# A change to a kernel

A Trainium2 kernel in raw Bass. Each change is traced through the code before it is run; then its result is given, and at the end why.

## The inputs

From the reference program:

~~~python
D_MODEL = 2048
BATCH = 1
SEQ = 256
DEPTH = 1
MIX_WIDTH = D_MODEL
POOL_WIDTH = MIX_WIDTH // 2
POOL_WINDOWS = (2, 4, 8, 16)
POOL_GROUP = POOL_WIDTH // len(POOL_WINDOWS)
ATTN_WIDTH = MIX_WIDTH - POOL_WIDTH
HEAD_DIM = 128
N_HEADS = ATTN_WIDTH // HEAD_DIM
DILATED_PATTERNS = ((128, 1), (512, 4), (2048, 16))
MAX_WINDOW = max(w for w, _ in DILATED_PATTERNS)
Q_BLOCK = 128
IN_WIDTH = POOL_WIDTH + 3 * ATTN_WIDTH
D_FF = 4 * D_MODEL
NORM_EPS = 1e-6
N_MEM = 256
D_MIX = D_MODEL
D_DELTA = D_MIX // 2
D_CONV = D_MIX - D_DELTA
DN_HEADS = 8
DN_HEAD_DIM = D_DELTA // DN_HEADS
DN_CONV_W = 4
DN_CHUNK = 64
CF_CONV_W = 31
XA_HEADS = 4
XA_HEAD_DIM = D_MODEL // XA_HEADS
D_FF_2 = 4 * D_MODEL
EPS = 1e-6
D_IN = 4 * D_DELTA + 2 * DN_HEADS + 2 * D_CONV
_drawn_inputs = setup_inputs
def setup_inputs(seed=0):
    out = dict(first_inputs(seed))
    for name, value in second_inputs(seed + 1).items():
        if name != "x":
            out[name + "_2"] = value
    return out
def setup_inputs(seed=0):
    import zlib
    import numpy as np
    out = dict(_drawn_inputs(seed))
    spreads = {}
    factors = {'norm_mix_g_2': 3.596,
     'dn_norm_g_2': 8.0,
     'cf_dw_b_2': 3.221,
     'cf_ln_g_2': 20.3,
     'cf_ln_b_2': 23.556,
     'norm_xa_g_2': 8.0,
     'norm_mem_g_2': 8.0,
     'norm_mlp_g_2': 12.62,
     'norm_final_g_2': 22.649}
    for name, (base, spread) in spreads.items():
        noise = np.random.default_rng([zlib.crc32(name.encode()), seed]).standard_normal(out[name].shape)
        drawn = base * np.exp(spread * noise) if base else spread * noise
        out[name] = __import__('jax').numpy.asarray(drawn.astype(out[name].dtype))
    for name, factor in factors.items():
        out[name] = (out[name] * factor).astype(out[name].dtype)
    return out
~~~

## The kernel

This version passes the check below. Parts that the changes do not touch are left out, as marked.

~~~python
from contextlib import ExitStack
import numpy as np
import concourse.bass as bass
from concourse import mybir
F32 = mybir.dt.float32
F32R = mybir.dt.float32r
ACT = mybir.ActivationFunctionType
ALU = mybir.AluOpType
AX_X = mybir.AxisListType.X
P = 128
T = 256
TT = T // P
D = 2048
KT = D // P
FF = 4 * D
HALF = FF // 2
HK = HALF // P
EPS = 1e-6
COLS = 1024
BANK = 512
STEP = 2
# ... lines 22 to 24 left out
SIDE = 32
HEADS = 8
HD = 128
CHUNK = 64
# ... lines 29 to 33 left out
XHEADS = 4
XHD = D // XHEADS
XDT = XHD // P
# ... lines 37 to 42 left out
    same = (i[:, None] // CHUNK) == (i[None, :] // CHUNK)
# ... lines 44 to 72 left out
        self.eng, self.sem, self.n = eng, sem, 0
# ... lines 74 to 78 left out
def build(nc, x, mem, vectors, squares, alibi, pool_avg, w_in, pool_w, pool_scale, w_out, w_up, w_down,
          final_g, w_in2, a_log, dt_bias, w_out2, wq, wk, wv, wo, w1, w2, final_g2, out):
    ctx = ExitStack()
    with ctx:
        def sem(name):
            return ctx.enter_context(nc.semaphore(name))
# ... lines 85 to 87 left out
        def at(name, shape, where, dtype=F32):
            return nc.alloc_sbuf_tensor_at(name, shape, dtype, offset=base + int(where * KB))
        X = at("residual", [P, TT, D], 0)
        HHI = at("stationary_hi", [P, KT, T], 16, F32R)
        HLO = at("stationary_lo", [P, KT, T], 32, F32R)
# ... lines 93 to 151 left out
        rden = small("rden", [P, 2, 2])
# ... lines 153 to 175 left out
        XT = units_at("inverse_t", 3)
# ... lines 177 to 180 left out
        KBG = at("k_beta_decayed", [P, TT, HEADS, HD], slot(0))
        U = at("u", [P, TT, HEADS, HD], slot(5))
        WT = at("w_t", [P, HEADS, T], slot(7))
# ... lines 184 to 220 left out
        KV = at("kv", [P, 4, TT, COLS], slot(1))
        V_0, K_0, K_1, V_1 = (KV[:, n] for n in range(4))
        KXT = at("kx_t", [P, KT, T], slot(8))
        QX = at("qx", [P, TT, D], slot(5))
        QXT = at("qx_t", [P, KT, T], slot(2))
        PX = at("probs", [P, 2, TT, T], slot(7))
        PXT = at("xprobs_t", [P, 2, TT, T], slot(7) + 4)
        ps = ctx.enter_context(nc.psum_tensor("ps", [P, 8, BANK], F32))
# ... lines 229 to 264 left out
        ht_hi = sem("ht_hi")
        ht_lo = sem("ht_lo")
# ... lines 267 to 320 left out
        kbg_ready = sem("kbg_ready")
# ... lines 322 to 346 left out
        c_sq_summed = sem("c_sq_summed")
        c_var = sem("c_var")
        c_rstd = sem("c_rstd")
        c_diag = sem("c_diag")
        c_spread = sem("c_spread")
        uw_done = sem("uw_done")
        uw_ready = sem("uw_ready")
        state_ready = sem("state_ready")
        sd_ready = sem("sd_ready")
        ws_done = sem("ws_done")
        vn_ready = sem("vn_ready")
        qs_ready = sem("qs_ready")
# ... lines 359 to 369 left out
        kx_ready = sem("kx_ready")
        xscored = sem("xscored")
        xmax = sem("xmax")
# ... lines 373 to 380 stand in the diff
        S_MLP, P_MLP = S_OUT + 2 * PS, P_OUT + 2
        HALF_STEPS = 4 * PS + 2 * (HK // STEP)
        HALF_PASSES = 6
# ... lines 384 to 396 left out
        (H_IN, H_OUT, H_MLP, H_IN2, H_MEM, H_OUT2, H_XQ, H_XO, H_MLP2) = range(9)
# ... lines 398 to 429 left out
        def wait_used(eng, name):
# ... lines 431 to 444 left out
            else:
                h, half = name
                eng.wait_ge(ht_hi, KT * h + KT // 2 * (half + 1))
                eng.wait_ge(ht_lo, KT * h + KT // 2 * (half + 1))
# ... lines 449 to 472 left out
            tokens = [i for i in ALL if i not in BY_POOL.get(name, ())]
            move(eng, name, tokens, hidden_landed, moved(name)[0] - 64 * len(tokens))
        def move_by_pool(eng, name):
# ... lines 476 to 482 stand in the diff
        def gain(k):
            return VEC[:, k // P, k % P:k % P + 1]
        def rstd_of(n, t):
# ... lines 486 to 500 left out
        def _(sp):
# ... lines 502 to 507 left out
            def load_pass(s0, w, c0, first=0, behind=None, move=None):
                for k in range(PS):
                    load(s0 + k, blocks(w)[(first + k) % PS, :, :, c0:c0 + COLS])
                    if k == behind:
                        move()
            def load_x(n, first, end):
                cols = slice(first * P, end * P)
                sp.dma_start(X[:, :, cols], x.rearrange("(t p) d -> p t d", p=P)[:, :, cols]).then_inc(x_landed[n], 16)
            def load_mlp(m, s0, p_m, h, up, down):
                rows = down.rearrange("(h s j p) n -> h s p j n", h=2, j=STEP, p=P)
                for half in range(2):
                    h0, p0, q0 = s0 + half * HALF_STEPS, p_m + half * HALF_PASSES, 8 * m + 4 * half
                    for p in range(4):
                        c0 = half * HALF + p * COLS
                        for k in range(PS):
                            load(h0 + p * PS + k, blocks(up)[k, :, :, c0:c0 + COLS])
# ... lines 524 to 527 left out
                    for d in range(2):
                        for k in range(HK // STEP):
                            load(h0 + 4 * PS + d * (HK // STEP) + k, rows[half, k, :, :, d * COLS:(d + 1) * COLS])
# ... lines 531 to 586 left out
        def _(pool):
# ... lines 588 to 596 left out
            def root(n, width, power=None, times=None):
                cols = slice(TT * n, TT * n + TT)
# ... lines 599 to 648 left out
            move_by_pool(pool, "mm0")
            move_by_pool(pool, "mm1")
            move_by_pool(pool, "gl")
            pool.wait_ge(ht_hi, KT * (H_MEM + 1))
            pool.wait_ge(ht_lo, KT * (H_MEM + 1))
            pool.memset(CIN31[:, :, 0:DW - 1], 0.0).then_inc(pad31_ready, 1)
            pool.wait_ge(uw_done, 2)
            pool.wait_ge(exps_ready, 1)
            for n in range(1, T // CHUNK - 1):
                pool.wait_ge(state_ready, n)
                pool.tensor_tensor(SD[:], ST[:], egl[:, n, :].unsqueeze(2).broadcast_to([P, HEADS, HD]), ALU.mult).then_inc(sd_ready, 1)
            pool.wait_ge(osq_ready, 1)
            own.mark(pool.tensor_scalar(osum[:], osum[:], 1.0 / HD, EPS, ALU.mult, ALU.add))
# ... lines 662 to 681 left out
            for t in range(TT):
                col = slice(TT * N_F2 + t, TT * N_F2 + t + 1)
# ... lines 684 to 693 left out
        def _(pe):
# ... lines 695 to 702 left out
            def turn8(src, half, group):
                turn_tiles(src, KT // 2 * half, KT // 2 * (half + 1), group)
# ... lines 705 to 711 left out
            def stationary(h, k=KT):
                pe.wait_ge(ht_hi, KT * h + k)
                pe.wait_ge(ht_lo, KT * h + k)
# ... lines 715 to 741 left out
            def as_it_comes(s, t):
                for j in range(STEP):
                    k = STEP * s + j
                    xh = HHI[:, k, t * P:(t + 1) * P]
                    xl = HLO[:, k, t * P:(t + 1) * P]
                    if t == 0:
                        pe.wait_ge(ht_hi, k + 1)
# ... lines 749 to 754 left out
                    if t == 0:
                        pe.wait_ge(ht_lo, k + 1)
# ... lines 757 to 795 left out
            def mlp(m, s_m, p_m, h):
                pe.wait_ge(ht_lo, KT * h + KT // 2)
# ... lines 798 to 822 left out
            def during_wq_in(k, j):
# ... lines 824 to 826 left out
                elif (k, j) == (6, 0):
                    pe.wait_ge(ht_lo, KT * H_IN + KT)
# ... lines 829 to 831 left out
                elif (k, j) == (2, 0):
                    pe.wait_ge(x_landed[0], 32)
                    pe.wait_ge(ht_lo, KT * H_IN + KT // 2)
# ... lines 835 to 912 left out
            pe.wait_ge(ht_lo, KT * H_OUT + KT // 2)
# ... lines 914 to 928 left out
            def during_q(k, j):
                if (k, j) == (PS - 2, 0):
                    stationary(H_IN2)
                    pe.wait_ge(ba_split, 2)
                    for f in range(KT):
                        if f:
                            pe.matmul(ps[0:NBA, 4, 0:T], BAW[:, f, 0:NBA], HLO[:, f, :], start=False, stop=False)
                        last = pe.matmul(ps[0:2 * NBA, 4, 0:T], BAW[:, f, :], HHI[:, f, :], start=f == 0, stop=f == KT - 1)
                        if f == 0:
                            pe.matmul(ps[0:NBA, 4, 0:T], BAW[:, f, 0:NBA], HLO[:, f, :], start=False, stop=False)
# ... lines 939 to 944 left out
            def during_k(k, j):
                if (k, j) == (5, 0):
# ... lines 947 to 952 left out
                    for n in range(T // CHUNK):
                        r = CHUNK * (n % 2)
                        last = pe.matmul(ps[:, n % 2, 32 + n // 2 * HEADS:32 + (n // 2 + 1) * HEADS], ONES[r:r + CHUNK, :],
                                         gate[r:r + CHUNK, n // 2, :], start=True, stop=True)
# ... lines 957 to 966 left out
            def during_ga(k, j):
# ... lines 968 to 986 left out
                elif k == 6:
                    pe.wait_ge(qk2_ready, 3)
                    for n in range(U16):
                        for r in (0, CHUNK):
                            u = (n + r // CHUNK * HEADS) % U16
                            t, h = u // HEADS, u % HEADS
                            tokens = slice(t * P + r, t * P + r + CHUNK)
                            last = pe.matmul(ps[r:r + CHUNK, 4 + u // 4, (u % 4) * P:(u % 4 + 1) * P],
# ... lines 995 to 1010 left out
            def during_wk0(k, j):
                if j:
                    return
                if k == 4:
                    pe.wait_ge(v_ready, 1)
                    for u in range(U16):
                        t, h = u // HEADS, u % HEADS
                        last = pe.matmul(ps[:, 4 + u // 4, (u % 4) * P:(u % 4 + 1) * P], XT[:, u, :], VTOK[:, t, h * HD:(h + 1) * HD], start=True, stop=True)
                    last.then_inc(uw_done, 1)
                elif k == 5:
                    pe.wait_ge(uw_ready, 1)
# ... lines 1022 to 1029 stand in the diff
                    return
                n = k // 2
                t, r = n // 2, CHUNK * (n % 2)
                rows = slice(r, r + CHUNK)
                if k == 0:
                    return
                if k % 2 == 0:
# ... lines 1037 to 1040 left out
                    other = slice(CHUNK - r, P - r)
                    for h in range(HEADS):
                        tokens = slice(t * P + r, t * P + r + CHUNK)
                        pe.matmul(ps[rows, 4 + h // 4, (h % 4) * P:(h % 4 + 1) * P], WT[:, h, tokens], ST[:, h, :], start=True, stop=True)
                        last = pe.matmul(ps[other, 6 + h // 4, (h % 4) * P:(h % 4 + 1) * P], QT2[:, h, tokens], ST[:, h, :], start=True, stop=True)
                    last.then_inc(ws_done, 1)
                else:
                    pe.wait_ge(kdec_ready, 1)
                    if n == 0:
                        pe.wait_ge(uw_ready, 2)
# ... lines 1051 to 1053 left out
                    if n + 1 < T // CHUNK:
                        for h in range(HEADS):
                            last = pe.matmul(ps[:, 4 + h // 4, (h % 4) * P:(h % 4 + 1) * P], KTOK[rows, t, h * HD:(h + 1) * HD], U[rows, t, h, :], start=True, stop=True)
# ... lines 1057 to 1061 left out
            def during_wv1(k, j):
                if (k, j) == (6, 0):
                    left(P_KV + 2)
                    pe.wait_ge(o_final, TT)
                    turn8(lambda k, t: O[:, t, k, :], 0, 1)
# ... lines 1067 to 1083 left out
            pe.wait_ge(ht_lo, KT * H_IN2 + KT // 2)
# ... lines 1085 to 1103 left out
            pe.wait_ge(ht_lo, KT * H_OUT2 + KT // 2)
            gemm_pass(S_OUT2, P_OUT2, during_out0, H_OUT2)
            gemm_pass(S_OUT2 + PS, P_OUT2 + 1)
            pe.wait_ge(ht_lo, KT * H_XQ + KT // 2)
            gemm_pass(S_Q, P_Q, None, H_XQ)
            def xscores(h, b0):
                for q in range(TT):
                    for d in range(XDT):
                        last = pe.matmul(ps[:, b0 + h % 2, q * T:(q + 1) * T], QXT[:, XDT * h + d, q * P:(q + 1) * P],
# ... lines 1113 to 1133 stand in the diff
                    left(P_Q)
                    turn_rows(lambda c, t: QX[:, t, c * P:(c + 1) * P], 1, kx_turned)
                elif k == 3:
# ... lines 1137 to 1145 left out
            def during_wo0(k, j):
                if (k, j) == (0, 1):
                    left(P_Q + 1)
                    turn_rows(lambda c, t: QX[:, t, COLS + c * P:COLS + (c + 1) * P], 0, kx_turned)
# ... lines 1150 to 1153 left out
                elif (k, j) == (2, 0):
                    xturn(2, 0)
                    xturn(3, 0)
# ... lines 1157 to 1162 stand in the diff
            gemm_pass(S_O + PS, P_O + 1)
            mlp(1, S_MLP2, P_MLP2, H_MLP2)
            last_two_steps(S_END - 2)
        @block.scalar
        def _(act):
            own = Own(act, act_own)
            def split_next(s):
# ... lines 1170 to 1175 left out
                act.activation(WHI[:, s % NSPLIT], RAW[:, s % NRAW], ACT.Copy).then_inc(hi_ready, 1)
# ... lines 1177 to 1179 left out
            def split_turned(h, g, half, group):
                split_tiles(h, g, KT // 2 * half, KT // 2 * (half + 1), group)
            def split_tiles(h, g, first, end, group):
                for k in range(first, end):
                    act.wait_ge(turned, TURNED[h] + k // 2 + 1)
                    v = ps[:, 4 * group + (k % 8) // 2, (k % 2) * T:(k % 2 + 1) * T]
                    if g is None:
                        act.activation(HHI[:, k, :], v, ACT.Copy).then_inc(ht_hi, 1)
                    else:
                        act.activation(HHI[:, k, :], v, ACT.Copy, scale=gain(g(k))).then_inc(ht_hi, 1)
            def split_blocks(h, g0, half):
                wait_landed(act, (h, half))
                for m in range(KT // 2):
                    k = KT // 2 * half + m
                    act.activation(HHI[:, k, :].rearrange("p (j r) -> p j r", r=SIDE),
                                   blocks_of((h, half))[1][:, :, :, m, :].rearrange("p t i r -> p (t i) r"), ACT.Copy, scale=gain(g0 + k)).then_inc(ht_hi, 1)
            def left(s_end, p, t, dst, func=ACT.Copy, norm=None):
# ... lines 1197 to 1209 left out
            def mlp(m, s_m, p_m, norm, h, g_of):
                for half in range(2):
                    s0, p0, q0 = s_m + half * HALF_STEPS, p_m + half * HALF_PASSES, 8 * m + 4 * half
                    def hidden_hi(p):
                        act.wait_ge(hidden_squared, q0 + p + 1)
                        for t in range(TT):
                            act.activation(AHI[:, 8 * p:8 * p + 8, t * P:(t + 1) * P].rearrange("p m (i r) -> p m i r", r=SIDE),
                                           RS[:, t].rearrange("p i m r -> p m i r"), ACT.Copy).then_inc(at_hi, 1)
# ... lines 1218 to 1239 left out
            def turned_probs(h):
# ... lines 1241 to 1244 left out
                act.activation(PT1[:, s, :], ps[:, 2 + s, 0:NS], ACT.Copy).then_inc(pt_ready, 1)
            act.dma_start(X[:, :, 0:T], x.rearrange("(t p) d -> p t d", p=P)[:, :, 0:T]).then_inc(x_landed[0], 16)
            act.wait_ge(halves_ready, 1)
            act.activation(table_warm[:], halves[:, 0:1], ACT.Copy)
            act.wait_ge(vec_ready, 1)
            split_tiles(H_IN, lambda k: G_IN + k, 0, STEP, 1)
            act.wait_ge(first_landed, 16)
            act.activation(WHI[:, 0, 0], RAW[:, 0, 0], ACT.Copy).then_inc(first_hi, 1)
            act.wait_ge(raw_landed[0], 16)
            act.activation(WHI[:, 0, 1], RAW[:, 0, 1], ACT.Copy).then_inc(hi_ready, 1)
            split_tiles(H_IN, lambda k: G_IN + k, STEP, 2 * STEP, 1)
            for n in range(4):
                for k in range(PS):
# ... lines 1258 to 1268 left out
                    elif n in (1, 2) and k == 5:
                        wait_landed(act, ("aq", "ak")[n - 1])
                        act.activation((QT, KTT)[n - 1][:].rearrange("p h (j r) -> p h j r", r=SIDE),
                                       RS_U[:].rearrange("p t i m r -> p m (t i) r"), ACT.Copy).then_inc((qt_ready, kt_ready)[n - 1], 1)
# ... lines 1273 to 1287 left out
            for n in range(2):
                for k in range(PS):
                    if n > 0 or k >= AHEAD:
                        split_next(S_OUT + n * PS + k)
                    if (n, k) == (0, 2):
                        act.wait_ge(pooled, 1)
                        act.activation(DT[:].rearrange("p h t -> p (h t)"), ps[:, 4:8, :].rearrange("p b n -> p (b n)"), ACT.Copy).then_inc(pooled_ready, 1)
# ... lines 1295 to 1306 left out
            act.activation(BAW[:, :, 0:NBA], BARAW[:], ACT.Copy).then_inc(ba_split, 1)
            flat_low = ps[:, 0:4, :].rearrange("p b n -> p (b n)")
            flat_high = ps[:, 4:8, :].rearrange("p b n -> p (b n)")
            def conv_load(n):
# ... lines 1311 to 1314 left out
                act.activation(CIN[:, :, CONV - 1:].rearrange("p c (j r) -> p c j r", r=SIDE), RS[:].rearrange("p t i m r -> p m (t i) r"), ACT.Copy).then_inc(cin_ready, 1)
# ... lines 1316 to 1318 left out
            def back_store(n, dst):
                wait_landed(act, ("bq", None, "bv")[n])
                act.activation(dst[:, 0, :].rearrange("p (h i c) -> p h i c", h=HEADS, c=SIDE),
                               (RS_BQ, None, RS_BV)[n][:, :, 0].rearrange("p i h c -> p h i c"), ACT.Copy).then_inc(sec0, 1)
            def conv_store(dst, group):
                act.wait_ge(conv_back, 1)
                act.activation(dst[:, 0, :], ps[:, 4 * group:4 * group + 2, :].rearrange("p b n -> p (b n)"), ACT.Copy).then_inc(sec0, 1)
# ... lines 1326 to 1341 left out
            for k in range(PS):
# ... lines 1343 to 1354 left out
                elif k == 5:
                    act.wait_ge(gate_summed, 1)
                    act.activation(egl[:].rearrange("p (t b) h -> p b t h", b=2), ps[:, 0:2, 32:48].rearrange("p b (t h) -> p b t h", h=HEADS), ACT.Exp)
                    act.activation(gcs[:].rearrange("p t h -> p (t h)"), ps[:, 0, 0:U16], ACT.Copy).then_inc(gcs_ready, 1)
# ... lines 1359 to 1365 left out
            for k in range(PS):
# ... lines 1367 to 1371 left out
                elif k in (4, 5):
                    if k == 4:
                        act.wait_ge(rows_ready, 1)
                        act.activation(GROWS[0:U16, :], ps[0:U16, 4, 0:P], ACT.Copy).then_inc(diag_ready, 1)
# ... lines 1376 to 1394 left out
            for k in range(PS):
# ... lines 1396 to 1399 left out
                if k in (2, 3, 4):
                    act.wait_ge(qk2_turned, k - 1)
                    dst = (QT2, KT2[:], KBT)[k - 2]
                    act.activation(dst.rearrange("p h t -> p (h t)"), flat_high, ACT.Copy).then_inc(qk2_ready, 1)
# ... lines 1404 to 1408 left out
            def split_memory(n):
                for k in MEMORY_TILES[n]:
# ... lines 1411 to 1413 left out
                    act.activation(HHI[:, k, :].rearrange("p (j r) -> p j r", r=SIDE), RS_M[2 * k // KT][:, :, :, k % (KT // 2), :].rearrange("p t i r -> p (t i) r"),
                                   ACT.Copy, scale=gain(G_MEM + k)).then_inc(ht_hi, 1)
            for k in range(PS):
# ... lines 1417 to 1419 left out
                elif k == LEVELS:
                    act.wait_ge(w_done, k - 1)
                    act.wait_ge(xw_done, k - 2)
                    act.activation(WL[:], of_level(4), ACT.Copy).then_inc(inv_a, 1)
                    act.wait_ge(inv_done, 1)
                    act.wait_ge(inv_b, 1)
                    for r in (0, CHUNK):
                        rows, cols = slice(r, r + SIDE), slice(r + SIDE, r + CHUNK)
                        last = act.activation(XT[rows, 0:PAIRS, cols], of_level(6)[rows],
                                              ACT.Copy, scale=-1.0)
                    last.then_inc(inv_a, 1)
                split_memory(k)
            for k in range(PS):
# ... lines 1433 to 1438 left out
                elif k == 2:
                    wait_landed(act, "gl")
                    act.wait_ge(pad31_ready, 1)
                    act.activation(CIN31[:, :, DW - 1:].rearrange("p c (j r) -> p c j r", r=SIDE), RS_U[:].rearrange("p t i m r -> p m (t i) r"), ACT.Copy).then_inc(c31_in, 1)
                elif k == 3:
                    act.wait_ge(c31_in, 1)
                    act.wait_ge(bke_ready, 1)
                    for t in range(TT):
                        for h in range(HEADS):
                            last = act.activation(KBG[:, t, h, :], KTOK[:, t, h * HD:(h + 1) * HD], ACT.Copy, scale=bke[:, t, h:h + 1])
                    last.then_inc(kbg_ready, 1)
                elif k == 4:
                    act.wait_ge(uw_done, 1)
                    act.activation(U[:].rearrange("p t h d -> p (t h d)"), flat_high, ACT.Copy).then_inc(uw_ready, 1)
                elif k == 5:
                    act.wait_ge(uw_done, 2)
                    act.activation(WT[:].rearrange("p h t -> p (h t)"), flat_high, ACT.Copy).then_inc(uw_ready, 1)
                elif k == 6:
                    act.wait_ge(kbg_ready, 1)
                    act.wait_ge(exps_ready, 1)
                    for t in range(TT):
                        for h in range(HEADS):
                            v = KTOK[:, t, h * HD:(h + 1) * HD]
                            last = act.activation(v, v, ACT.Copy, scale=kd[:, t, h:h + 1])
                    last.then_inc(kdec_ready, 1)
            for k in range(PS):
# ... lines 1465 to 1468 left out
                if k == 1:
                    act.wait_ge(state_done, 1)
                    act.activation(ST[:], ps[:, 4:6, :].rearrange("p b (h d) -> p (b h) d", d=HD), ACT.Copy).then_inc(state_ready, 1)
                elif k == 3:
                    act.wait_ge(attn_done, 1)
                    act.activation(O[0:CHUNK, 0], ps[0:CHUNK, 6:8, :].rearrange("p b (h d) -> p (b h) d", d=HD), ACT.Copy).then_inc(qs_ready, 1)
                elif k % 2 == 0 and k:
                    n = k // 2
                    t, rows = n // 2, slice(CHUNK * (n % 2), CHUNK * (n % 2) + CHUNK)
                    other = slice(CHUNK - rows.start, P - rows.start)
                    act.wait_ge(ws_done, n)
                    act.activation(O[rows, t], ps[other, 6:8, :].rearrange("p b (h d) -> p (b h) d", d=HD), ACT.Copy).then_inc(qs_ready, 1)
            for k in range(PS):
# ... lines 1482 to 1494 left out
                if k in (5, 6):
                    t = k - 5
                    for h in range(HEADS):
                        u = t * HEADS + h
                        last = act.activation(O[:, t, h, :], O[:, t, h, :], ACT.Copy, scale=orst[:, u:u + 1])
                    last.then_inc(o_final, 1)
            for k in range(PS):
                split_next(S_KV + 3 * PS + k)
                if k == 0:
                    for t in range(TT):
                        left(S_KV + 3 * PS, P_KV + 2, t, V_0[:, t, :])
                elif k == 6:
                    split_turned(H_OUT2, lambda k: G_DN, 0, 1)
            for k in range(PS):
                split_next(S_OUT2 + k)
                if k == 0:
                    left(S_OUT2, P_KV + 3, 0, V_1[:, 0, :])
# ... lines 1512 to 1515 left out
                elif k in (3, 4):
                    act.wait_ge(c_final, k - 2)
                    for c in range(4 * k - 12, 4 * k - 8):
                        act.activation(CS[:, c, :], COUT31[:, c, :], ACT.Silu, scale=dw_vec(1, c), bias=dw_vec(2, c)).then_inc(cs_ready, 1)
                        act.wait_ge(cs_ready, c + 1)
                        act.activation(HHI[:, HEADS + c, :], CS[:, c, :], ACT.Copy).then_inc(ht_hi, 1)
            for k in range(PS):
                split_next(S_OUT2 + PS + k)
                if k in (1, 3):
                    n = (k - 1) // 2
                    wait_landed(act, ("xk0", "xk1")[n])
                    act.activation(KXT[:, 8 * n:8 * n + 8, :].rearrange("p h (j r) -> p h j r", r=SIDE),
                                   (RS_XQ, RS_U)[n][:].rearrange("p t i m r -> p m (t i) r"), ACT.Copy).then_inc(kx_ready, 1)
                elif k == 6:
                    split_blocks(H_XQ, G_XQ, 0)
            def xprobs_of(h, b0):
                s = h % 2
                act.wait_ge(xmax, h + 1)
                if h >= 2:
                    act.wait_ge(xturned, h - 1)
                for q in range(TT):
# ... lines 1537 to 1552 stand in the diff
                    split_next(S_Q + n * PS + k)
                    if (n, k) == (0, 1):
                        act.wait_ge(out1, P_OUT2 + 2)
                        squares_of(X, N_XQ, XQ_JUNK)
                    elif (n, k) == (0, 3):
                        split_blocks(H_XQ, G_XQ, 1)
                    elif (n, k) == (1, 0):
                        left(S_Q + PS, P_Q, 0, QX[:, 0, 0:COLS], norm=N_XQ)
                    elif (n, k) == (1, 2):
                        act.wait_ge(kx_turned, 1)
                        act.activation(QXT[:, 0:8, :].rearrange("p k t -> p (k t)"), flat_high, ACT.Copy).then_inc(kx_ready, 1)
                    elif (n, k) == (1, 4):
                        xprobs_of(0, 4)
                        xprobs_of(1, 4)
# ... lines 1567 to 1577 stand in the diff
                for k in range(PS):
                    if n > 0 or k >= AHEAD:
                        split_next(S_O + n * PS + k)
                    if (n, k) == (0, 1):
                        xprobs_of(2, 0)
                        xprobs_of(3, 0)
                    elif (n, k) == (0, 2):
# ... lines 1585 to 1592 stand in the diff
            mlp(1, S_MLP2, P_MLP2, N_MLP2, H_MLP2, G_MLP2)
            def square_last(t, c):
                act.wait_ge(last_added, 2 * t + c + 1)
                act.activation(ps[:, 2 * t + c, :], X[:, t, COLS + c * BANK:COLS + (c + 1) * BANK], ACT.Square,
                               accum_out=ss_last[:, t, c:c + 1]).then_inc(last_sq, 1)
            def scale_early(t, c):
# ... lines 1599 to 1601 left out
                act.activation(v, v, ACT.Copy, scale=rstd_of(N_F2, t)).then_inc(early_final, 1)
# ... lines 1603 to 1613 left out
        def _(dve):
            own = Own(dve, dve_own)
            def split_next(s):
# ... lines 1617 to 1620 left out
                dve.tensor_tensor(WLO[:, s % NRAW], RAW[:, s % NRAW], WHI[:, s % NSPLIT].bitcast(F32), ALU.subtract).then_inc(lo_ready, 1)
            def split_turned(h, g, half, group):
                split_tiles(h, g, KT // 2 * half, KT // 2 * (half + 1), group)
            def split_tiles(h, g, first, end, group):
                for k in range(first, end):
                    dve.wait_ge(ht_hi, KT * h + k // 2 * 2 + 2)
                    v = ps[:, 4 * group + (k % 8) // 2, (k % 2) * T:(k % 2 + 1) * T]
                    if g is None:
                        dve.tensor_tensor(HLO[:, k, :], v, HHI[:, k, :].bitcast(F32), ALU.subtract).then_inc(ht_lo, 1)
                    else:
                        dve.scalar_tensor_tensor(HLO[:, k, :], v, gain(g(k)), HHI[:, k, :].bitcast(F32), ALU.mult, ALU.subtract).then_inc(ht_lo, 1)
            def turn(name, rows, p):
                if name in RT_AFTER:
                    wait_landed(dve, RT_AFTER[name])
                for t, o in enumerate((out0, out1)):
                    dve.wait_ge(o, p + 1)
                    dve.transpose(blocks_of(name)[0][:, t, :].rearrange("p (g m r) -> p g m r", g=P // SIDE, r=SIDE),
                                  rows[:, t, :].rearrange("p (m g r) -> p g m r", g=P // SIDE, r=SIDE)).then_inc(blocks_turned, 1)
# ... lines 1639 to 1647 left out
            def split_blocks(h, g0, half):
                for m in range(KT // 2):
                    k = KT // 2 * half + m
                    dve.wait_ge(ht_hi, KT * h + k // 2 * 2 + 2)
                    dve.scalar_tensor_tensor(HLO[:, k, :].rearrange("p (j r) -> p j r", r=SIDE),
                                             blocks_of((h, half))[1][:, :, :, m, :].rearrange("p t i r -> p (t i) r"), gain(g0 + k),
                                             HHI[:, k, :].bitcast(F32).rearrange("p (j r) -> p j r", r=SIDE),
                                             ALU.mult, ALU.subtract).then_inc(ht_lo, 1)
# ... lines 1656 to 1663 left out
            def add_residual(s_end, p, c0):
                for t, o in enumerate((out0, out1)):
# ... lines 1666 to 1670 left out
                    v = X[:, t, c0:c0 + COLS]
# ... lines 1672 to 1675 left out
            def add_scaled(s_end, p, c0, norm):
# ... lines 1677 to 1688 left out
            def mlp(m, s_m, p_m, norm, h, g_of):
                for half in range(2):
# ... lines 1691 to 1706 left out
                    def hidden_lo(p):
                        for t in range(TT):
                            dve.wait_ge(at_hi, TT * (q0 + p) + t + 1)
                            tiles = slice(8 * p, 8 * p + 8), slice(t * P, (t + 1) * P)
                            dve.tensor_tensor(ALO[:, tiles[0], tiles[1]].rearrange("p m (i r) -> p m i r", r=SIDE),
                                              RS[:, t].rearrange("p i m r -> p m i r"),
                                              AHI[:, tiles[0], tiles[1]].bitcast(F32).rearrange("p m (i r) -> p m i r", r=SIDE), ALU.subtract).then_inc(at_lo, 1)
# ... lines 1714 to 1776 left out
            dve.tensor_tensor(WLO[:, 0, 0], RAW[:, 0, 0], WHI[:, 0, 0].bitcast(F32), ALU.subtract).then_inc(first_lo, 1)
            dve.wait_ge(hi_ready, 1)
            dve.tensor_tensor(WLO[:, 0, 1], RAW[:, 0, 1], WHI[:, 0, 1].bitcast(F32), ALU.subtract).then_inc(lo_ready, 1)
# ... lines 1780 to 1834 left out
            dve.tensor_tensor(BAW[:, :, NBA:], BARAW[:], BAW[:, :, 0:NBA].bitcast(F32), ALU.subtract).then_inc(ba_split, 1)
# ... lines 1836 to 1938 left out
            for k in range(PS):
# ... lines 1940 to 1950 left out
                elif 3 <= k < 3 + CONV:
                    if k == 6:
                        dve.wait_ge(gcs_ready, 1)
                        dve.tensor_tensor(kd[:].rearrange("p t h -> p (t h)"), ps[:, 0, 16:16 + U16], gcs[:].rearrange("p t h -> p (t h)"), ALU.subtract).then_inc(kd_sub, 1)
# ... lines 1955 to 1986 left out
            for k in range(PS):
# ... lines 1988 to 2008 left out
                elif k in (6, 7):
# ... lines 2010 to 2013 left out
                    dve.tensor_tensor(dst[:].rearrange("p u (b c) -> p u b c", c=CHUNK), grams.unsqueeze(2).broadcast_to([P, U16, 2, CHUNK]),
                                      DEC[:].rearrange("p u (b c) -> p u b c", c=CHUNK), ALU.mult).then_inc(gram_ready, 1)
                    if k == 7:
# ... lines 2017 to 2021 left out
                        for g in range(P // SIDE):
                            rows = slice(g * SIDE, (g + 1) * SIDE)
# ... lines 2024 to 2028 left out
            def split_memory(n):
                for k in MEMORY_TILES[n]:
                    dve.wait_ge(ht_hi, KT * H_MEM + k // 2 * 2 + 2)
                    dve.wait_ge(w_used, S_IN2 + 5 * PS + k // STEP + 1)
                    dve.scalar_tensor_tensor(HLO[:, k, :].rearrange("p (j r) -> p j r", r=SIDE),
                                             RS_M[2 * k // KT][:, :, :, k % (KT // 2), :].rearrange("p t i r -> p (t i) r"), gain(G_MEM + k),
                                             HHI[:, k, :].bitcast(F32).rearrange("p (j r) -> p j r", r=SIDE), ALU.mult, ALU.subtract).then_inc(ht_lo, 1)
            for k in range(PS):
# ... lines 2037 to 2043 left out
                elif k <= LEVELS:
# ... lines 2045 to 2051 left out
                    else:
                        dve.wait_ge(xn_ready, k - 1)
                        at_diagonal(XT[:, 0:PAIRS, :], XPT).then_inc(inv_b, 1)
# ... lines 2055 to 2066 left out
                elif k == LEVELS:
                    dve.wait_ge(inv_done, 1)
                    own.wait()
                    for r in (0, CHUNK):
                        rows, cols = slice(r, r + SIDE), slice(r + SIDE, r + CHUNK)
# ... lines 2072 to 2095 left out
            for k in range(PS):
                split_next(S_KV + PS + k)
                n = k // 2
                t, r = n // 2, CHUNK * (n % 2)
                rows = slice(r, r + CHUNK)
                if k == 0:
                    dve.wait_ge(uw_ready, 1)
                elif k % 2 == 0:
                    dve.wait_ge(ws_done, n)
                    dve.tensor_tensor(U[rows, t], U[rows, t], two(4)[rows], ALU.subtract).then_inc(vn_ready, 1)
                else:
                    if 1 <= n < T // CHUNK - 1:
# ... lines 2108 to 2110 left out
                    if r:
                        seen = slice(CHUNK if t == 0 else 0, P)
# ... lines 2113 to 2125 left out
            for k in range(PS):
                split_next(S_KV + 3 * PS + k)
                if k == 6:
                    split_turned(H_OUT2, lambda k: G_DN, 0, 1)
                conv31_step(3 * PS + k)
            for k in range(PS):
                split_next(S_OUT2 + k)
                if k in (5, 6):
                    if k == 6:
                        dve.wait_ge(ht_hi, KT * (H_OUT2 + 1))
                        dve.wait_ge(ht_lo, KT * (H_OUT2 + 1))
                    turn(("xk0", "xk1")[k - 5], (K_0, K_1)[k - 5], P_KV + k - 5)
                elif k == 0:
                    left(S_OUT2, P_KV + 3, V_1[:, 1, :])
# ... lines 2140 to 2157 left out
                elif k in (3, 4):
                    for c in range(4 * k - 12, 4 * k - 8):
                        dve.wait_ge(ht_hi, KT * H_OUT2 + HEADS + c + 1)
                        dve.tensor_tensor(HLO[:, HEADS + c, :], CS[:, c, :], HHI[:, HEADS + c, :].bitcast(F32), ALU.subtract).then_inc(ht_lo, 1)
# ... lines 2162 to 2171 left out
            def xmaxima(h, b0):
                s = h % 2
                dve.wait_ge(xscored, h + 1)
                if h >= 2:
                    dve.wait_ge(xprobs, h - 1)
# ... lines 2177 to 2196 stand in the diff
                        split_next(S_Q + n * PS + k)
                    if (n, k) == (0, 1):
                        turn_residual(H_XQ, 1)
                    elif (n, k) == (0, 3):
                        split_blocks(H_XQ, G_XQ, 1)
                    elif (n, k) == (1, 0):
                        left(S_Q + PS, P_Q, QX[:, 1, 0:COLS], N_XQ)
# ... lines 2204 to 2215 stand in the diff
                    if n > 0 or k >= AHEAD:
                        split_next(S_O + n * PS + k)
# ... lines 2218 to 2228 stand in the diff
                        turn_residual(H_MLP2, 0)
                    elif (n, k) == (1, 6):
                        split_blocks(H_MLP2, G_MLP2, 0)
# ... lines 2232 to 2237 left out
            def gain_last(t, c):
                dve.wait_ge(last_added, 2 * t + c + 1)
                cols = slice(COLS + c * BANK, COLS + (c + 1) * BANK)
# ... lines 2241 to 2256 left out
def kernel(**inputs):
# ... lines 2258 to 2262 left out
    def rows(*names):
# ... lines 2264 to 2267 left out
    vectors = _np.stack([
        rows("norm_mix_g", "attn_out_norm_g", "pool_out_norm_g", "norm_mlp_g", "norm_mix_g_2", "norm_xa_g_2", "norm_mem_g_2",
             "norm_mlp_g_2", "norm_final_g"),
        rows("dn_conv_w_2", "cf_dw_b_2", "cf_ln_g_2", "cf_ln_b_2", "dn_norm_g_2"),
# ... lines 2272 to 2291 left out
~~~

## The check

Each version is built for the chip and then run in the instruction-level simulator with its race detector on. The run must end, and the outputs must be finite and agree with the reference within bounds. A version can fail by a data race, a semaphore race, a deadlock, NaN or inf, wrong values, a read of memory that it has not written, or a refusal by the build. The simulator fills memory that was never written with NaN and refuses most reads of bytes that still belong to an earlier tile.

## Change 1, to the kernel above

~~~diff
--- before.py
+++ after.py
@@ -373,8 +373,8 @@
         xprobs = sem("xprobs")
         xturned = sem("xturned")
         xpt = sem("xpt")
-        xnormed = sem("xnormed")
         xatt = sem("xatt")
+        xout = sem("xout")
         PS = D // (STEP * P)
         S_IN, P_IN = 0, 0
         S_OUT, P_OUT = S_IN + 4 * PS, P_IN + 4
@@ -476,7 +476,7 @@
             tokens = BY_POOL[name]
             move(eng, name, tokens, second_landed, moved(name)[1] - 64 * len(tokens))
         MEMORY_TILES = [range(0)] * 3 + [range(4), range(4, 6), range(6, 8), range(8, 10), range(10, 12), range(12, 14), range(14, 16)]
-        TURNED = {H_IN: 0, H_OUT: 8, H_OUT2: 16}
+        TURNED = {H_IN: 0, H_OUT: 8, H_OUT2: 16, H_XO: 20}
         (N_IN, N_ATT, N_POOL, N_MLP, N_F1, N_IN2, N_MEM, N_XQ, N_MLP2, N_F2) = range(NORMS)
         G_IN, G_OUT, G_MLP, G_IN2, G_XQ, G_MEM, G_MLP2, G_F1 = 0, 16, 32, 48, 64, 80, 96, 112
         G_DN = P + CONV * QK_TILES + 3 * HEADS
@@ -1022,8 +1022,10 @@
                     pe.wait_ge(kbg_ready, 1)
                     for h in range(HEADS):
                         for t in range(TT):
-                            last = pe.matmul(ps[:, 4 + h // 2, (h % 2) * T + t * P:(h % 2) * T + (t + 1) * P],
-                                             KBG[:, t, h, :], XT[:, t * HEADS + h, :], start=True, stop=True)
+                            for r in (0, CHUNK):
+                                c0 = (h % 2) * T + t * P + r
+                                last = pe.matmul(ps[:, 4 + h // 2, c0:c0 + CHUNK], KBG[r:r + CHUNK, t, h, :],
+                                                 XT[r:r + CHUNK, t * HEADS + h, r:r + CHUNK], start=True, stop=True)
                     last.then_inc(uw_done, 1)
             def during_wk1(k, j):
                 if j:
@@ -1113,21 +1115,22 @@
                                          KXT[:, XDT * h + d, :], start=d == 0, stop=d == XDT - 1)
                 last.then_inc(xscored, 1)
             def xturn(h, b0):
-                pe.wait_ge(xnormed, h + 1)
+                pe.wait_ge(xprobs, h + 1)
                 for k in range(TT):
                     for q in range(TT):
                         last = pe.transpose(ps[:, b0 + 2 + h % 2, k * T + q * P:k * T + (q + 1) * P], PX[:, h % 2, q, k * P:(k + 1) * P], IDENT)
                 last.then_inc(xturned, 1)
             def xattend(h, b0):
                 pe.wait_ge(xpt, h + 1)
-                for d in range(XDT):
-                    c0 = (h % 2) * XHD + d * P
+                for q in range(TT):
                     for k in range(TT):
-                        last = pe.matmul(ps[:, b0 + 2 * (h % 2) + d // 2, (d % 2) * T:(d % 2 + 1) * T],
-                                         (V_0, V_1)[h // 2][:, k, c0:c0 + P], PXT[:, h % 2, k, :], start=k == 0, stop=k == TT - 1)
-                    if d % 2:
-                        last.then_inc(xatt, 1)
+                        last = pe.matmul(ps[:, b0 + 2 * (h % 2) + q, :], PXT[:, h % 2, k, q * P:(q + 1) * P],
+                                         (V_0, V_1)[h // 2][:, k, (h % 2) * XHD:(h % 2 + 1) * XHD], start=k == 0, stop=k == TT - 1)
+                last.then_inc(xatt, 1)
             def during_wq1(k, j):
+                if (k, j) == (7, 1):
+                    pe.wait_ge(xout, 2)
+                    turn8(lambda k, t: QX[:, t, k * P:(k + 1) * P], 0, 1)
                 if j:
                     return
                 if k == 2:
@@ -1157,6 +1160,9 @@
                 elif (k, j) == (3, 0):
                     xattend(2, 0)
                     xattend(3, 0)
+                elif (k, j) == (3, 1):
+                    pe.wait_ge(xout, XHEADS)
+                    turn8(lambda k, t: QX[:, t, k * P:(k + 1) * P], 1, 0)
             gemm_pass(S_Q + PS, P_Q + 1, during_wq1)
             pe.wait_ge(ht_lo, KT * H_XO + KT // 2)
             gemm_pass(S_O, P_O, during_wo0, H_XO)
@@ -1537,16 +1543,11 @@
                     last = act.activation(PX[:, s, q, :], ps[:, b0 + s, q * T:(q + 1) * T], ACT.Exp, bias=nmax[:, s, q:q + 1],
                                           scale=float(XHD) ** -0.5, accum_out=den[:, h, q:q + 1])
                 last.then_inc(xprobs, 1)
-            def split_attended(h, b0):
-                for n in range(2):
-                    act.wait_ge(xatt, 2 * h + n + 1)
-                    k = XDT * h + 2 * n
-                    act.activation(HHI[:, k:k + 2, :].rearrange("p k t -> p (k t)"), ps[:, b0 + 2 * (h % 2) + n, :], ACT.Copy).then_inc(ht_hi, 2)
             def xturned_probs(h, b0):
                 s = h % 2
                 act.wait_ge(xturned, h + 1)
                 if h >= 2:
-                    act.wait_ge(xatt, 2 * (h - 1))
+                    act.wait_ge(xatt, h - 1)
                 act.activation(PXT[:, s].rearrange("p k t -> p (k t)"), ps[:, b0 + 2 + s, :], ACT.Copy).then_inc(xpt, 1)
             for n in range(2):
                 for k in range(PS):
@@ -1567,11 +1568,9 @@
                     elif (n, k) == (1, 5):
                         xturned_probs(0, 4)
                         xturned_probs(1, 4)
-                    elif (n, k) == (1, 6):
-                        split_attended(0, 4)
-                        split_attended(1, 4)
             split_next(S_O)
             left(S_Q + 2 * PS, P_Q + 1, 0, QX[:, 0, COLS:2 * COLS], norm=N_XQ)
+            split_turned(H_XO, None, 0, 1)
             act.wait_ge(kx_turned, 2)
             act.activation(QXT[:, 8:16, :].rearrange("p k t -> p (k t)"), flat_low, ACT.Copy).then_inc(kx_ready, 1)
             for n in range(2):
@@ -1585,8 +1584,7 @@
                         xturned_probs(2, 0)
                         xturned_probs(3, 0)
                     elif (n, k) == (0, 3):
-                        split_attended(2, 0)
-                        split_attended(3, 0)
+                        split_turned(H_XO, None, 1, 0)
                     elif (n, k) == (1, 6):
                         split_blocks(H_MLP2, G_MLP2, 0)
             ahead(S_MLP2)
@@ -2177,20 +2175,14 @@
                 own.mark(dve.tensor_reduce(nmax[:, s, :], ps[:, b0 + s, :].rearrange("p (q k) -> p q k", q=TT), AX_X, ALU.max))
                 own.wait()
                 dve.tensor_scalar(nmax[:, s, :], nmax[:, s, :], -float(XHD) ** -0.5, None, ALU.mult).then_inc(xmax, 1)
-            def xnormalised(h):
+            def xweighted(h, b0):
                 s = h % 2
-                dve.wait_ge(xprobs, h + 1)
+                dve.wait_ge(xatt, h + 1)
                 own.mark(dve.reciprocal(rden[:, s, :], den[:, h, :]))
                 own.wait()
                 for q in range(TT):
-                    last = dve.tensor_scalar(PX[:, s, q, :], PX[:, s, q, :], rden[:, s, q:q + 1], None, ALU.mult)
-                last.then_inc(xnormed, 1)
-            def split_attended(h, b0):
-                for n in range(2):
-                    k = XDT * h + 2 * n
-                    dve.wait_ge(ht_hi, KT * H_XO + k + 2)
-                    dve.tensor_tensor(HLO[:, k:k + 2, :].rearrange("p k t -> p (k t)"), ps[:, b0 + 2 * (h % 2) + n, :],
-                                      HHI[:, k:k + 2, :].bitcast(F32).rearrange("p k t -> p (k t)"), ALU.subtract).then_inc(ht_lo, 2)
+                    last = dve.tensor_scalar(QX[:, q, h * XHD:(h + 1) * XHD], ps[:, b0 + 2 * s + q, :], rden[:, s, q:q + 1], None, ALU.mult)
+                last.then_inc(xout, 1)
             for n in range(2):
                 for k in range(PS):
                     if n > 0 or k >= AHEAD:
@@ -2204,12 +2196,11 @@
                     elif (n, k) == (1, 4):
                         xmaxima(0, 4)
                         xmaxima(1, 4)
-                        xnormalised(0)
-                        xnormalised(1)
                     elif (n, k) == (1, 6):
-                        split_attended(0, 4)
-                        split_attended(1, 4)
+                        xweighted(0, 4)
+                        xweighted(1, 4)
             split_next(S_O)
+            split_turned(H_XO, None, 0, 1)
             left(S_Q + 2 * PS, P_Q + 1, QX[:, 1, COLS:2 * COLS], N_XQ)
             for n in range(2):
                 for k in range(PS):
@@ -2218,11 +2209,10 @@
                     if (n, k) == (0, 1):
                         xmaxima(2, 0)
                         xmaxima(3, 0)
-                        xnormalised(2)
-                        xnormalised(3)
                     elif (n, k) == (0, 3):
-                        split_attended(2, 0)
-                        split_attended(3, 0)
+                        xweighted(2, 0)
+                        xweighted(3, 0)
+                        split_turned(H_XO, None, 1, 0)
                     elif (n, k) == (1, 0):
                         add_residual(S_O + PS, P_O, 0)
                     elif (n, k) == (1, 1):
~~~

### Trace

1. The diff, in order.
 - Semaphore `xnormed` goes and `xout` comes.
 - `TURNED` gains `H_XO: 20`.
 - `during_wk0` at k == 5 splits each K=128 product into two K=64 products (`KBG`, `XT`, banks 4 to 7).
 - `xturn` waits `xprobs`. `xattend` puts queries on partitions and raises `xatt` once per head.
 - `during_wq1` (7,1) and `during_wo0` (3,1) transpose `QX`.
 - ACT drops `split_attended`, rescales one `xatt` wait, and adds `split_turned(H_XO, ...)` twice.
 - DVE drops `xnormalised` and `split_attended`, and adds `xweighted` and two `split_turned`.

2. `TURNED`. `H_OUT2` starts at 16, and its only printed turn is `turn8(..., 0, 1)`: eight tiles, one increment per pair, reaching 20. For `H_XO`, k=0 waits 20+0+1 = 21, k=7 waits 24, k=8 waits 25 and k=15 waits 28. The two new `turn8` calls give four each, ending at 28. The `turn_rows` calls raise `kx_turned`, so they do not disturb the count.

3. Attention shapes. The transpose puts `PX[:, s, q, kP:(k+1)P]` at column `k*T + q*P`, so `PXT[:, s, k, qP:..]` is keys by queries. With rhs `V[:, k, 512 columns]` the output is 128 queries by 512 fp32, exactly one bank. Start at k=0 and stop at k=1 form one group per bank. Head 0 uses banks 4,5 and head 1 uses 6,7; heads 2,3 with b0=0 use 0,1 and 2,3. The shapes are legal.

4. Does head 0's output overwrite scores still in use in bank 5? `pe.wait_ge(xpt, h + 1)` needs ACT's `xturned_probs(0)` at (1,5). That follows both `xprobs_of` calls at (1,4) on ACT's FIFO, and `xprobs_of(1)` itself waited for DVE's `xmax`. Head 1 writes banks 6,7 after `xpt` 2, when both transposed copies have been read. These places close.

5. Deferred normalisation. `den[:, h, :]` is written by ACT before `xprobs`; PE waits `xprobs`, later raises `xatt`, and DVE waits `xatt >= h+1`. `rden` is marked and waited on before its use as a scalar. `PXT` reuse: head 2 waits `xatt` 1 and head 3 waits 2, which matches one increment per head. `PX` reuse by heads 2,3 still waits `xturned` 1 and 2. Normalising after the value product is algebraically the same.

6. `QX`. `xweighted(0,1)` writes columns 0 to 1023, whose queries were transposed for `QXT` before the scores that led to `xatt`. The (7,1) turn waits `xout` 2. At that time `left` of pass P_Q+1 writes columns 1024 to 2047, which are disjoint. `xweighted(2,3)` writes those after the turn at (0,1), and (3,1) waits `xout` 4. No unwritten half is read.

7. Stationary reuse. `HHI`/`HLO` tiles 0 to 7 belong to steps 0 to 3 of the query pass, and ACT's wait on `turned` 21 comes from PE step 7. Tiles 8 to 15 are replaced only after (3,1) of the next pass, when the query pass is over. PE waits `ht_lo` KT*H_XO+8 before the output pass reuses banks 4 to 7, so all eight readers there have finished. Each DVE wait on `ht_hi` covers a pair, so ACT has left that bank. The internal second-half wait of `gemm_pass` is not printed, though its two increments per pair total the same as the old count.

8. Could the order hang? DVE at (1,6) waits `xatt`, then gives `xout`, which releases PE's (7,1). ACT finishes the query `left`, then splits; DVE splits before its own `left`. ACT's `left` needs PE's t=0 half of the pass, which ends before (7,1). The `kx_turned` 2 wait follows ACT's split, so PE can reach (0,1) once `ht_lo` arrives. At (0,3), DVE gives `xout` 4 before waiting on ACT. No cycle appears.

9. The `KBG` product. lhsT is `KBG[r:r+64, t, h, :]` (64 by 128), rhs is `XT[r:r+64, u, r:r+64]` (64 by 64), and the output is 128 partitions by 64 columns. For h=0, t=0 the columns are 0 to 63 and 64 to 127 of bank 4; for h=1, t=1 they are 384 to 447 and 448 to 511. All 512 columns are covered, as before. The dropped products are between different chunks; the host mask `same` separates chunks, so those blocks of the inverse should be zero. Values remain right if each product lands.

10. Are the two halves safe against each other? r=0 occupies array rows 0 to 63 and r=64 occupies rows 64 to 127: different row tiles, issued back to back. Both write bank 4, all four quadrants, with no wait between. The Trainium skill's PSUM page says different row tiles may not access one bank at the same time, that software must keep them apart, and that two such writes in one bank × quadrant raise the collision error or give wrong sums. Disjoint columns do not help.

11. Does PE order close that? The TensorE page says matmuls start and finish in program order, but matmuls on distinct row groups run concurrently, starting about 4 ns apart. In-order completion therefore does not separate their writes. The sequence alternates r = 0, 64, 0, 64 inside each bank for h = 0 to 7; nothing waits until the final `uw_done`. The old K=128 product used all rows and had no such neighbour.

12. Contrast with the printed gate sum: `ps[:, n % 2, ...]` with `ONES[r:r + CHUNK, :]` and `r = CHUNK * (n % 2)` gives r=0 bank 0 and r=64 bank 1, and ACT reorders `b t` to cope. There each row tile has its own bank; the new loop gives both the same one.

13. Weighing. The cross-attention rewrite closes on counts, banks and order. The remaining fault is the pair of row tiles writing one bank unordered at `during_wk0` k == 5, which is met before any of the attention. Whether the detector models row tiles is not shown, so some chance of passing stays. The forecast is a PSUM bank conflict there.

Verdict before the run: it fails with a data race (chance of passing: 42 in 100).

### Result

The version failed with a data race.

~~~text
PsumBankConflict: PSUM bank conflict (core 0): PE WRITE(ps) and the earlier PE WRITE(ps) both use PSUM bank 4, partitions 0-31, and nothing orders them: the earlier instruction is PE instruction #6148 and engine PE is only synchronized with PE instructions through #6123. PSUM collision: two Tensor Engine matmuls from different row tiles (stationary operands at SBUF partitions 0 and 64, tiling mode 64x128) write the same PSUM bank quadrant (partitions 0-127 and 0-127) without ordering. The PE array runs different row tiles of one tiling mode concurrently; on trn2 this is NRT error 1004 (PSUM_COLLISION) at 4 or more fp32 columns per matmul and silently wrong sums at 1-2 columns.
Prior Instruction I-8777 :  PE Matmult wait:S[kbg_ready]>=1 out=[dt.float32@ps_set+2048:[[4096, 128], [1, 64]]] in=[dt.float32@inverse_t_119_set:[[2048, 64], [1, 64]], dt.float32@k_beta_decayed_126_set:[[2048, 64], [1, 128]]] start_tensor_calc=True stop_tensor_calc=True tile_size=(64, 128) tile_position=(0, 0) 
Current Instruction I-8778 :  PE Matmult out=[dt.float32@ps_set+2112:[[4096, 128], [1, 64]]] in=[dt.float32@inverse_t_119_set+131136:[[2048, 64], [1, 64]], dt.float32@k_beta_decayed_126_set+131072:[[2048, 64], [1, 128]]] start_tensor_calc=True stop_tensor_calc=True tile_size=(64, 128) tile_position=(64, 0) 
~~~

## Trying a fix

Step 10 found it: I-8777 (SBUF partition 0, ps+2048) and I-8778 (partition 64, ps+2112) are the r=0 and r=64 `KBG` products, both in bank 4. Each row tile needs its own banks, and the `WT` copy must restore token order, as step 12's gate sum does.

~~~diff
--- before.py
+++ after.py
@@ -1024,6 +1024,6 @@
                         for t in range(TT):
                             for r in (0, CHUNK):
-                                c0 = (h % 2) * T + t * P + r
-                                last = pe.matmul(ps[:, 4 + h // 2, c0:c0 + CHUNK], KBG[r:r + CHUNK, t, h, :],
+                                c0 = (h % 4) * P + t * CHUNK
+                                last = pe.matmul(ps[:, 4 + 2 * (r // CHUNK) + h // 4, c0:c0 + CHUNK], KBG[r:r + CHUNK, t, h, :],
                                                  XT[r:r + CHUNK, t * HEADS + h, r:r + CHUNK], start=True, stop=True)
                     last.then_inc(uw_done, 1)
@@ -1459,5 +1459,6 @@
                 elif k == 5:
                     act.wait_ge(uw_done, 2)
-                    act.activation(WT[:].rearrange("p h t -> p (h t)"), flat_high, ACT.Copy).then_inc(uw_ready, 1)
+                    act.activation(WT[:].rearrange("p h t -> p (h t)").rearrange("p (u b c) -> p b u c", b=2, c=CHUNK),
+                                   flat_high.rearrange("p (b u c) -> p b u c", b=2, c=CHUNK), ACT.Copy).then_inc(uw_ready, 1)
                 elif k == 6:
                     act.wait_ge(kbg_ready, 1)
~~~

With r=0 only in banks 4 and 5 and r=64 only in 6 and 7, no two row tiles share a bank. Each bank takes 4 heads by 2 token tiles by 64 columns, exactly 512. With u = 2h + t, PSUM offset 1024b + 64u + c goes to `WT` offset 128u + 64b + c, which is token 128t + 64b + c of head h. The risks are the chained rearrange and a later fault in the attention rewrite; both look small. Chance of passing: 86 in 100.

The patched version passed the check.

The pass bears out the bank separation and the matching token order of the `WT` copy. The patched version was not run on a chip. It cures the fault: both K=64 products stay and may still overlap, with no wait added, and nothing of the change is given up. The two hunks were tested only together. The printed gate sum already gives each row tile its own bank and needs no such mend.

## Why change 1 failed

The deciding rule is in the message and the Trainium skill's PSUM page: different row tiles must not write one bank × quadrant at once, and disjoint columns do not help. Before the change each product was K=128 and used every row, so it had no such neighbour. A chip would be harmed: message and page both give error 1004 for pairs this wide; this pair was not run there.

The trace in hindsight. The forecast was right. Steps 10 and 11 decided it and hold: one bank, two row tiles, no wait, and in-order completion that does not separate the writes. Step 12's contrast also holds, and the patched version follows it. The result settles step 13's doubt, "Whether the detector models row tiles": it does. Steps 7 and 8 rested partly on left-out lines (`gemm_pass`, ACT's and DVE's `left`). The failing run does not test them; the patched version keeps the attention rewrite and passed.

To carry over. When matmuls of one tiling mode run on different row tiles, as when one is split along its contraction at different SBUF start partitions, check that those with no ordering wait or explicit drain between them do not write the same PSUM bank and 32-partition quadrant; disjoint columns there are not enough.
